# A change to a kernel

A Trainium2 kernel in Tile for eight cores. Each change is traced through the code before it is run; then its result is given, and at the end why.

## The inputs

From the reference program:

~~~python
D_MODEL = 1024
BATCH = 1
SEQ = 512
DEPTH = 2
GRID_W = 64
CTX_LEN = 256
RET_HEADS = 4
RET_DIM = 64
RET_W = RET_HEADS * RET_DIM
RET_CHUNK = 128
MLA_HEADS = 8
MLA_NOPE = 64
MLA_ROPE = 32
MLA_V = 64
MLA_Q_RANK = 256
MLA_KV_RANK = 128
MLA_W = MLA_HEADS * MLA_V
POOL_GROUPS = 4
POOL_WINDOWS = (2, 4, 8, 16)
POOL_W = D_MODEL - RET_W - MLA_W
POOL_GDIM = POOL_W // POOL_GROUPS
MIX_W = RET_W + MLA_W + POOL_W
IN_SIZES = (RET_W, RET_W, RET_W, RET_W, MLA_Q_RANK, MLA_KV_RANK, MLA_ROPE, POOL_W)
IN_W = sum(IN_SIZES)
D_FF = 4 * D_MODEL
Q_BLOCK = 128
ROPE_BASE = 10000.0
EPS = 1e-6
kernel_name = "hybrid_retention_mla_pool_dit"
_drawn_inputs = setup_float32
def setup_float32(seed: int = 0) -> dict:
    key = jax.random.key(0)
    ks = jax.random.split(key, 20)
    f32 = jnp.float32
    def nrm(k, shape, fan_in):
        return jax.random.normal(k, shape, f32) * (fan_in ** -0.5)
    def gain(k, shape):
        return 1.0 + 0.02 * jax.random.normal(k, shape, f32)
    base = 1.0 - 2.0 ** (-5.0 - jnp.arange(RET_HEADS, dtype=f32))
    logit = jnp.log(base) - jnp.log1p(-base)
    ret_decay_logit = jnp.broadcast_to(logit, (DEPTH, 2, RET_HEADS)) + 0.1 * jax.random.normal(ks[12], (DEPTH, 2, RET_HEADS), f32)
    return {
        "x": jax.random.normal(ks[0], (BATCH, SEQ, D_MODEL), f32),
        "c": jax.random.normal(ks[1], (BATCH, D_MODEL), f32),
        "ctx": jax.random.normal(ks[2], (BATCH, CTX_LEN, D_MODEL), f32),
        "c_ctx": jax.random.normal(ks[3], (D_MODEL,), f32),
        "w_ada": nrm(ks[4], (DEPTH, D_MODEL, 6 * D_MODEL), D_MODEL),
        "b_ada": 0.01 * jax.random.normal(ks[5], (DEPTH, 6 * D_MODEL), f32),
        "norm_mix": gain(ks[6], (DEPTH, D_MODEL)),
        "w_in": nrm(ks[7], (DEPTH, D_MODEL, IN_W), D_MODEL),
        "q_norm": gain(ks[8], (DEPTH, MLA_Q_RANK)),
        "w_uq": nrm(ks[9], (DEPTH, MLA_Q_RANK, MLA_HEADS * (MLA_NOPE + MLA_ROPE)), MLA_Q_RANK),
        "kv_norm": gain(ks[10], (DEPTH, MLA_KV_RANK)),
        "w_ukv": nrm(ks[11], (DEPTH, MLA_KV_RANK, MLA_HEADS * (MLA_NOPE + MLA_V)), MLA_KV_RANK),
        "ret_decay_logit": ret_decay_logit,
        "w_pool": nrm(ks[13], (DEPTH, POOL_GROUPS, POOL_GDIM, POOL_GDIM), POOL_GDIM),
        "pool_scale": 1.0 + 0.1 * jax.random.normal(ks[14], (DEPTH, POOL_W), f32),
        "w_out": nrm(ks[15], (DEPTH, MIX_W, D_MODEL), MIX_W),
        "norm_mlp": gain(ks[16], (DEPTH, D_MODEL)),
        "w_ff1": nrm(ks[17], (DEPTH, D_MODEL, D_FF), D_MODEL),
        "w_ff2": nrm(ks[18], (DEPTH, D_FF, D_MODEL), D_FF),
        "norm_final": gain(ks[19], (D_MODEL,)),
    }
def setup_float32(seed=0):
    import zlib
    import numpy as np
    out = dict(_drawn_inputs(seed))
    spreads = {}
    factors = {'norm_mix': 4.255, 'q_norm': 8.0, 'kv_norm': 8.0, 'norm_mlp': 2.839, 'norm_final': 2.899}
    for name, (base, spread) in spreads.items():
        noise = np.random.default_rng([zlib.crc32(name.encode()), seed]).standard_normal(out[name].shape)
        drawn = base * np.exp(spread * noise) if base else spread * noise
        out[name] = __import__('jax').numpy.asarray(drawn.astype(out[name].dtype))
    for name, factor in factors.items():
        out[name] = (out[name] * factor).astype(out[name].dtype)
    return out
def setup_inputs():
    return {k: jnp.asarray(v).astype(jnp.bfloat16) for k, v in setup_float32(0).items()}
~~~

## The kernel

This version passes the check below. Parts that the changes do not touch are left out, as marked.

~~~python
from contextlib import ExitStack
import numpy as np
import concourse.bass as bass
from concourse import mybir
from concourse.masks import make_identity
BF = mybir.dt.bfloat16
F32 = mybir.dt.float32
H16 = mybir.dt.float16
A = mybir.AluOpType
AF = mybir.ActivationFunctionType
X = mybir.AxisListType.X
EPS = 1e-6
# ... lines 13 to 31 left out
def _tables():
# ... lines 33 to 36 left out
    qk = np.concatenate([np.concatenate([c / 8, c], 0), np.concatenate([s / 8, s], 0)], 1)
# ... lines 38 to 43 left out
    perm = np.zeros((128, 128))
# ... lines 45 to 50 left out
        for length, n, off in ((512, 256, 0), (256, 128, 1024)):
# ... lines 52 to 64 left out
def kernel(tc, ins, outs):
    nc = tc.nc
    t_fin, t_qk, t_q, t_kpe, t_perm, t_band = _tables()
    d_qk = nc.inline_tensor(t_qk, name="tab_qk")
    d_q = nc.inline_tensor(t_q, name="tab_q")
    d_kpe = nc.inline_tensor(t_kpe, name="tab_kpe")
    d_perm = nc.inline_tensor(t_perm, name="tab_perm")
# ... lines 72 to 79 left out
    sb = es.enter_context(tc.sbuf_pool(name="sb", bufs=1))
    psa = es.enter_context(tc.psum_pool(name="psa", bufs=2))
    psb = es.enter_context(tc.psum_pool(name="psb", bufs=4))
    V, S, T, G, SP = nc.vector, nc.scalar, nc.tensor, nc.gpsimd, nc.sync
    sync_dep = mybir.DependencyInfo(mybir.DependencyClass.Sync, mybir.DependencyReason.DATA)
    pid = nc.partition_id()
    hf = pid // 4
    hd = pid % 4
    def after(i, *deps):
        for d in deps:
            tc.add_manual_dep(i.ins, d.ins.name, sync_dep, reason="pace")
        return i
    def pA():
        return psa.tile([128, 1024], F32, name="pA", tag="A")
    def pB():
        return psb.tile([128, 512], F32, name="pB", tag="B")
    def st(shape, dt, name, l=""):
        return sb.tile(shape, dt, name=f"{name}{l}", tag=name)
# ... lines 98 to 102 left out
    xt = sb.tile([96, 1024], BF, name="xt")
    wAg = sb.tile([128, 8, 256], BF, name="wAg")
    wAc = sb.tile([128, 8, 416], BF, name="wAc")
    wB = sb.tile([128, 8, 256], BF, name="wB")
# ... lines 107 to 111 left out
    tabqk = sb.tile([128, 1024], H16, name="tabqk")
    tabq = sb.tile([128, 512], H16, name="tabq")
    tabk = sb.tile([128, 64], H16, name="tabk")
    perm = sb.tile([128, 128], H16, name="perm")
# ... lines 116 to 118 left out
    pscale = sb.tile([128, 2], BF, name="pscale")
# ... lines 120 to 123 left out
        return SP.dma_start(out=wAc[:, k0:k1], in_=win(l)[:, k0:k1, 1024:1440])
    def load_wag(l):
        return SP.dma_start(out=wAg[:], in_=win(l)[:, :, 768:1024])
    def load_wb(l, c, src):
        return SP.dma_start(out=wB[:, :, c:c + 64], in_=win(l)[:, :, bass.ds(hd * 64 + src, 64)])
    def load_small(l):
        src = ins["w_uq"][l].rearrange("(k p) n -> p k n", p=128)
        a = SP.dma_start(out=wuq[:, :, 0:96], in_=src[:, :, bass.ds(pid * 96, 96)])
        b = SP.dma_start(out=wukv[:], in_=ins["w_ukv"][l, :, bass.ds(pid * 128, 128)])
        return a, b
    def load_wout(l, i):
        src = ins["w_out"][l]
        if i < 2:
            return SP.dma_start(out=wout[0:64, 4 * i:4 * i + 4, :], in_=src[256 + 256 * i:512 + 256 * i, :].rearrange("(r p) n -> p r n", p=64))
        off = hf * 768 if i == 2 else 768 - hf * 768
        return SP.dma_start(out=wout[64:128, 4 * i - 8:4 * i - 4, :], in_=src[bass.ds(off, 256), :].rearrange("(r p) n -> p r n", p=64))
    def load_w1(l, k0, k1):
        return SP.dma_start(out=w1[:, k0:k1, :], in_=ins["w_ff1"][l].rearrange("(k p) n -> p k n", p=128)[:, k0:k1, :])
    def load_w2(l, k0, k1):
        return SP.dma_start(out=w2[:, k0:k1, :], in_=ins["w_ff2"][l].rearrange("(k p) n -> p k n", p=128)[:, k0:k1, :])
    def load_ada(l, j0, j1):
        return SP.dma_start(out=ada[:, j0 * 1024:j1 * 1024], in_=ins["w_ada"][l, :, j0 * 1024:j1 * 1024])
    SP.dma_start(out=crow[0:1, :], in_=ins["c"][:, :])
    SP.dma_start(out=crow[1:2, :], in_=ins["c_ctx"][:].unsqueeze(0))
    load_ada(0, 0, 2)
    S.dma_start(out=xt[0:64, :], in_=ins["x"][0])
    S.dma_start(out=xt[64:96, :], in_=ins["ctx"][0])
    S.preload_act_table_set("natural_log_exp_and_others")
    SP.dma_start(out=hbase[:], in_=d_base[bass.ds(pid, 1)].rearrange("o p n -> (o p) n"))
    S.dma_start(out=dec[:], in_=ins["ret_decay_logit"][:, :, :].rearrange("l d h -> (l d h)").unsqueeze(0))
    SP.dma_start(out=rows1[0:96, :], in_=ins["b_ada"][:, :].rearrange("l (r p) -> (l r) p", p=128))
    SP.dma_start(out=rows1[96:112, :], in_=ins["norm_mix"][:, :].rearrange("l (r p) -> (l r) p", p=128))
    load_wac(0, 0, 4)
    SP.dma_start(out=rows1[112:128, :], in_=ins["norm_mlp"][:, :].rearrange("l (r p) -> (l r) p", p=128))
    SP.dma_start(out=rows2[0:8, :], in_=ins["norm_final"][:].rearrange("(r p) -> r p", p=128))
    SP.dma_start(out=rows2[8:12, :], in_=ins["q_norm"][:, :].rearrange("l (r p) -> (l r) p", p=128))
    SP.dma_start(out=rows2[12:14, :], in_=ins["kv_norm"][:, :])
# ... lines 161 to 164 left out
    ones = {}
    for n in (1024, 256, 128, 64):
        ones[n] = sb.tile([128, 128], BF, name=f"ones{n}")
# ... lines 168 to 171 left out
    vv = sb.tile([128, 6, 128], H16, name="vv")
    hL = sb.tile([128, 8, 512], H16, name="hL")
# ... lines 174 to 177 left out
    mixr = [sb.tile([128, 8, t], H16, name=f"mixr{t}") for t in (96, 64)]
    LATP = ((0, 3), (3, 6), (6, 8))
    CTXP = ((0, 4), (4, 8))
    ffrL = [sb.tile([128, 8, (b - a) * 64], H16, name=f"ffrL{a}") for a, b in LATP]
    ffrC = [sb.tile([128, 8, (b - a) * 32], H16, name=f"ffrC{a}") for a, b in CTXP]
    modg = [sb.tile([128, 8, n], F32, name=f"modg{i}") for i, n in enumerate((32, 64, 96))]
# ... lines 184 to 197 left out
    def send(dst, src, repeat=None, rearrange=None, sync=None, sizes=None):
        s = sems.pop(0)
        inc = cc.remote_dma_broadcast_einops(dst, src, remote_sem=s, repeat=repeat, rearrange=rearrange, sizes=sizes)
        trig = cc.last_trigger
        cc.wait_inc(s, inc, acquire=[dst if sync is None else sync])
        return trig
# ... lines 204 to 210 left out
    nfin = cT[:, 128:136]
# ... lines 212 to 219 left out
    def mods_send(j0, j1, dst):
        p = pB()
        n = (j1 - j0) * 16
        for m in range(j0 * 8, j1 * 8):
            o = (m - j0 * 8) * 2
            T.matmul(p[:, o:o + 2], lhsT=ada[:, m * 128:(m + 1) * 128], rhs=scb[:], start=True, stop=True)
        ms = st([128, n], F32, f"ms{n}")
        ms_inst.append(V.tensor_copy(ms[:], p[:, 0:n]))
        return send(dst[:], ms[:], repeat="R p f -> S p R f")
# ... lines 229 to 240 left out
    TT = (64, 32)
    C0 = (0, 64)
    x = [sb.tile([128, 8, n], F32, name=f"x{n}") for n in TT]
    xg = [sb.tile([128, 8, n], F32, name=f"xg{n}") for n in TT]
    sq = [sb.tile([128, 8, n], BF, name=f"sq{n}") for n in TT]
    h = [sb.tile([128, 8, n], H16, name=f"h{n}") for n in TT]
    def build_lg():
        pd = pB()
        T.matmul(pd[:, 0:16], lhsT=one_row[:], rhs=dec[:], start=True, stop=True)
        V.tensor_copy(dsel[:].unsqueeze(2), pd[:, 0:16].rearrange("p (a h) -> p a h", h=4)[:, :, bass.ds(hd, 1)])
        S.activation(dab[:], dsel[:], AF.Abs)
        S.activation(dab[:], dab[:], AF.Exp, scale=-1.0)
        S.activation(dab[:], dab[:], AF.Ln, bias=1.0)
    def build_lg2():
        V.scalar_tensor_tensor(lg[:], dsel[:], 0.0, dab[:], A.min, A.subtract)
        V.tensor_scalar(nlg[:], lg[:], -1.0, None, A.mult)
        V.tensor_scalar(lgb[:], lg[:], hbase[:, 0:1], None, A.mult)
        lgb1 = lgb[:].rearrange("p (l d) -> p l d", d=2)[:, :, 1]
        V.tensor_scalar(lgb1, lgb1, -1.0, None, A.mult)
# ... lines 260 to 263 left out
    lgb = sb.tile([128, 4], F32, name="lgb")
    dpos = sb.tile([128, 1280], H16, name="dpos")
    def build_pos(op, dst):
        for lo, hi, c in ((0, 1024, 0), (1024, 1280, 1)):
            V.tensor_scalar(dst[:, lo:hi], io[:, lo:hi], hbase[:, c:c + 1], 0.0, A.add, op)
    D = [sb.tile([128, 1792], H16, name="D")] * 2
    E1 = sb.tile([128, 1280], H16, name="E1")
    E2 = sb.tile([128, 1280], H16, name="E2")
    E3 = sb.tile([128, 1024], H16, name="E3")
    def decay_exp_a(l):
        n = 1280 if l == 0 else 1024
        S.activation(E1[:, 0:n], dpos[:, 0:n], AF.Exp, scale=lg[:, 2 * l:2 * l + 1])
        S.activation(E2[:, 0:n], io[:, 0:n], AF.Exp, scale=nlg[:, 2 * l + 1:2 * l + 2])
# ... lines 277 to 287 stand in the diff
    for g in range(2):
        S.copy(x[g][:], px[:, :, C0[g]:C0[g] + TT[g]])
    for g in range(2):
# ... lines 291 to 296 stand in the diff
        for k in range(8):
            T.matmul(pn[:, C0[g]:C0[g] + TT[g]], lhsT=ones[1024][:], rhs=sq[g][:, k, :], start=k == 0, stop=k == 7)
    r0 = st([128, 96], F32, "rn")
    S.activation(r0[:], pn[:, 0:96], AF.Ln, bias=eps[:])
    S.activation(r0[:], r0[:], AF.Exp, scale=-0.5)
    T.transpose(pt[:, 0:128], rows1[:], ident[:])
    T.transpose(pt[:, 128:142], rows2[:], ident[0:14, 0:14])
    S.copy(cT[:, 0:142], pt[:, 0:142])
# ... lines 305 to 318 stand in the diff
        S.activation(r[:], pn[:, o:o + TT[g]], AF.Ln, bias=eps[:])
        S.activation(r[:], r[:], AF.Exp, scale=-0.5)
        return r
    def norm_apply(r, g, k0, k1, shift):
        shp = [128, k1 - k0, TT[g]]
        V.tensor_tensor(xg[g][:, k0:k1], xg[g][:, k0:k1], r[:].unsqueeze(1).to_broadcast(shp), A.mult)
        V.tensor_tensor(h[g][:, k0:k1], xg[g][:, k0:k1], shift[:, k0:k1, g:g + 1].to_broadcast(shp), A.add)
        dst = (hL, hC)[g]
        return send_tok(dst[:, k0:k1], h[g][:, k0:k1])
    silug = sb.tile([128, 4, 96], H16, name="silug")
    def prep_weights(l):
        wk2 = st([128, 8, 64], BF, "wk2", l)
        V.tensor_copy(wk2[:, :, 0:32], wAc[:, :, 384:416])
        V.tensor_copy(wk2[:, :, 32:48], wAc[:, :, 400:416])
        V.tensor_copy(wk2[:, :, 48:64], wAc[:, :, 384:400])
        return wk2
    def prep_uq():
        V.tensor_copy(wuq[:, :, 96:112], wuq[:, :, 80:96])
        V.tensor_copy(wuq[:, :, 112:128], wuq[:, :, 64:80])
    def prep_v(l):
        wvm = st([128, 8], F32, "wvm", l)
        V.tensor_reduce(wvm[:], wB[:, :, 128:192], axis=X, op=A.add)
        V.tensor_scalar(wvm[:], wvm[:], 1.0 / 64.0, None, A.mult)
        wvu = st([128, 8, 128], H16, "wvu", l)
        V.tensor_tensor(wvu[:, :, 0:64], wB[:, :, 128:192], wvm[:].unsqueeze(2).to_broadcast([128, 8, 64]), A.subtract)
        G.tensor_copy(wvu[:, :, 64:128], wB[:, :, 192:256])
        return wvu
    kt_inst = []
    def own_stage(l, g, wk2):
        n = TT[g]
        ms = (2,) if l == 1 and g == 1 else (2, 0, 1)
        pc = pB()
# ... lines 351 to 366 left out
        if g == 0:
            kt = st([128, 64], F32, "kt", l)
            kt_inst.append(V.tensor_tensor(kt[64:128, :], pk[0:64, 0:64], tabk[64:128, :], A.mult))
            V.tensor_tensor(kpx[64:96, :], kt[64:96, :], kt[96:128, :], A.add)
        else:
            V.tensor_copy(kpx[64:96, :], pk[0:32, 0:n])
        rc = st([128, 2, n], F32, f"rc{n}", l)
        q0 = 0 if m0 == 0 else 1
        S.activation(rc[:, q0:2], p2[:, 0:128].rearrange("p (m t) -> p m t", t=64)[:, q0:2, 0:n], AF.Ln, bias=eps[:])
        S.activation(rc[:, q0:2], rc[:, q0:2], AF.Exp, scale=-0.5)
        cn = st([128, 3, n], H16, f"cn{n}", l)
        for m in ms:
            gcol = 136 + 2 * l + m if m < 2 else 140 + l
            V.scalar_tensor_tensor(cn[:, m], pcv[:, m], cT[:, gcol:gcol + 1], rc[:, m // 2], A.mult, A.mult)
        dst = (cL, cC)[g]
        send_tok(dst[:, m0:3], cn[:, m0:3])
        kd = kf[64:96, 0:512] if g == 0 else kf[64:96, 512:768]
        return send(kd.rearrange("p (r t) -> p r t", r=8), kpx[64:96, :], repeat="R p f -> S p R f", sync=kd)
    def gate_stage(l):
        pg = pB()
        for i in range(2):
            for g in range(2 - l):
                for k in range(8):
                    T.matmul(pg[:, i * 128 + C0[g]:i * 128 + C0[g] + TT[g]], lhsT=wAg[:, k, i * 128:i * 128 + 128], rhs=h[g][:, k, :], start=k == 0, stop=k == 7)
        Tq = 96 if l == 0 else 64
        pgv = pg[:, 0:256].rearrange("p (i t) -> p i t", t=128)[:, :, 0:Tq]
        sg_ = st([128, 2, 96], F32, "sg", l)
        sg = sg_[:, :, 0:Tq]
        S.activation(sg, pgv, AF.Exp, scale=-1.0)
        S.activation(sg, sg, AF.Ln, bias=1.0)
        S.activation(sg, sg, AF.Exp, scale=-1.0)
        sv = silug[64:128, :, 0:Tq].rearrange("p (i e) t -> p e i t", e=2)
        for e in range(2):
            V.tensor_tensor(sv[:, e], pgv[e * 64:e * 64 + 64], sg[e * 64:e * 64 + 64], A.mult)
# ... lines 401 to 424 stand in the diff
            T.matmul(qk[:, 0:256], lhsT=wB[:, k, 0:128], rhs=hC[:, k, :], start=k == 0, stop=k == 7)
        S.copy(M.kh[:, 512:768], qk[64:128, 0:256])
        if M.l == 0:
            S.mul(M.qh[:, 256:384], qk[0:64, bass.ds(hf * 128, 128)], 0.125)
    def v_proj(M, t0, t1):
        vu = pB()
        for t in range(t0, t1):
            for k in range(8):
                lt = hL[:, k, t * 128:t * 128 + 128] if t < 4 else hC[:, k, t * 128 - 512:t * 128 - 384]
                T.matmul(vu[:, (t - t0) * 128:(t - t0) * 128 + 128], lhsT=lt, rhs=M.wvu[:, k, :], start=k == 0, stop=k == 7)
        S.copy(M.vus[:, t0:t1], vu[:, 0:(t1 - t0) * 128].rearrange("p (a b) -> p a b", b=128))
    def mla_lat(M):
        l = M.l
        qa = pB()
        for m in range(2):
            T.matmul(qa[:], lhsT=wuq[:, m, :], rhs=cL[:, m, :], start=m == 0, stop=m == 1)
        kn = pB()
        T.matmul(kn[0:64, :], lhsT=wukv[:, 0:64], rhs=cL[:, 2, :], start=True, stop=True)
        pv = pB()
        for t in range(4):
            T.matmul(pv[:, t * 64:t * 64 + 64], lhsT=cL[:, 2, t * 128:t * 128 + 128], rhs=wukv[:, 64:128], start=True, stop=True)
        M.qf = st([128, 768], H16, "qf", l)
        qt = st([128, 512], F32, "qt", l)
        S.mul(M.qf[0:64, 0:512], qa[0:64, :], qscale)
        V.tensor_tensor(qt[64:128, :], qa[64:128, :], tabq[64:128, :], A.mult)
        V.tensor_tensor(M.qf[64:96, 0:512], qt[64:96, :], qt[96:128, :], A.add)
        S.copy(kf[0:64, 0:512], kn[0:64, :])
        S.copy(vv[:, 0:4, 0:64], pv[:, 0:256].rearrange("p (a b) -> p a b", b=64))
    def mla_ctx(M):
        kn = pB()
# ... lines 455 to 461 left out
        pv = pB()
# ... lines 463 to 465 left out
    def pool_stage(M):
        l = M.l
        n = 384 if l == 0 else 256
        pp = pB()
        for t in range(4):
            T.matmul(pp[0:64, 0:256], lhsT=M.vus[:, t, 64:128], rhs=band[:, t * 256:t * 256 + 256], start=t == 0, stop=t == 3)
        if l == 0:
            for t in range(2):
                T.matmul(pp[0:64, 256:384], lhsT=M.vus[:, 4 + t, 64:128], rhs=band[:, 1024 + t * 128:1152 + t * 128], start=t == 0, stop=t == 1)
        pls = st([64, 384], H16, "pls", l)
        S.copy(pls[:, 0:n], pp[0:64, 0:n])
        M.pls = pls
    def pool_out(M):
        l = M.l
        n = 384 if l == 0 else 256
        py = pB()
        T.matmul(py[64:128, 0:n], lhsT=wpool[:, l, :], rhs=M.pls[:, 0:n], start=True, stop=True)
        V.tensor_scalar(M.mix[64:128, bass.ds(4 - hf * 4, 4), 0:64], py[64:128, 0:256].rearrange("p (r t) -> p r t", t=64), pscf[64:128, l:l + 1], None, A.mult)
        if l == 0:
            V.tensor_scalar(M.mix[64:128, bass.ds(4 - hf * 4, 4), 64:96], py[64:128, 256:384].rearrange("p (r t) -> p r t", t=32), pscf[64:128, l:l + 1], None, A.mult)
    def scores(M, t):
        s = pA()
        lq = M.qf[0:96, t * 128:t * 128 + 128]
        if t < 4:
            T.matmul(s[:, 0:512], lhsT=lq, rhs=kf[0:96, 0:512], start=True, stop=True)
            T.matmul(s[:, 512:768], lhsT=lq, rhs=kf[0:96, 512:768], start=True, stop=True)
        else:
            T.matmul(s[:, 0:256], lhsT=lq, rhs=kf[0:96, 512:768], start=True, stop=True)
        n = 768 if t < 4 else 256
        V.tensor_reduce(mxz[:, t, 96:97], s[:, 0:n], axis=X, op=A.max)
    def max_row(M, i):
        p = pB()
        for u in range(2):
            T.matmul(p[0:97, u * 128:u * 128 + 128], lhsT=mxz[:, 2 * i + u, :], rhs=ident[:], start=True, stop=True)
        S.mul(M.qf[96:97, i * 256:i * 256 + 256], p[96:97, 0:256], -1.0)
    def probs(M, i, jp):
        p = pB()
        for u in range(2):
            j = 2 * jp + u
# ... lines 505 to 533 stand in the diff
            for u in range(2):
                t = 2 * i + u
                T.matmul(s[:, u * 256:u * 256 + 256], lhsT=M.kh[:, t * 128:t * 128 + 128], rhs=M.qh[:, 0:256], start=True, stop=True)
            V.tensor_tensor(M.SA[:, i * 512:i * 512 + 512], s[:], D[M.l][:, i * 512:i * 512 + 512], A.mult)
        else:
            for u in range(2):
                T.matmul(s[:, u * 128:u * 128 + 128], lhsT=M.kh[:, 512 + u * 128:640 + u * 128], rhs=M.qh[:, 256:384], start=True, stop=True)
            V.tensor_tensor(M.SA[:, 1536:1792], s[:, 0:256], D[M.l][:, 1536:1792], A.mult)
    def ret_pv(M):
        L0 = M.l == 0
        M.pr = pr = pB()
        for t in range(6):
            T.matmul(pr[64:128, 0:256], lhsT=M.vus[:, t, 0:64], rhs=M.SA[:, t * 256:t * 256 + 256], start=t == 0, stop=t == 5)
        if L0:
            for t in range(2):
                T.matmul(pr[64:128, 256:384], lhsT=M.vus[:, 4 + t, 0:64], rhs=M.SA[:, 1536 + t * 128:1664 + t * 128], start=t == 0, stop=t == 1)
        n = 384 if L0 else 256
        M.sqr = st([128, 384], BF, "sqr", M.l)
        S.activation(M.sqr[64:128, 0:n], pr[64:128, 0:n], AF.Square)
    def ret_out(M):
        L0 = M.l == 0
        n = 384 if L0 else 256
        pw = pB()
        T.matmul(pw[64:128, 0:n], lhsT=ones[64][64:128, 0:64], rhs=M.sqr[64:128, 0:n], start=True, stop=True)
        rr = st([128, 384], F32, "rr", M.l)
        S.activation(rr[64:128, 0:n], pw[64:128, 0:n], AF.Ln, bias=eps[64:128])
        S.activation(rr[64:128, 0:n], rr[64:128, 0:n], AF.Exp, scale=-0.5)
        mix, pr = M.mix, M.pr
        V.tensor_tensor(mix[64:128, bass.ds(hf * 4, 4), 0:64], pr[64:128, 0:256].rearrange("p (r t) -> p r t", t=64), rr[64:128, 0:256].rearrange("p (r t) -> p r t", t=64), A.mult)
        if L0:
            V.tensor_tensor(mix[64:128, bass.ds(hf * 4, 4), 64:96], pr[64:128, 256:384].rearrange("p (r t) -> p r t", t=32), rr[64:128, 256:384].rearrange("p (r t) -> p r t", t=32), A.mult)
    def new_mix(l):
        M = Mix()
        M.l = l
# ... lines 568 to 626 stand in the diff
        gs = (0, 1) if L0 else (0,)
        mr = mixr[l]
        V.tensor_tensor(mr[64:128, bass.ds(hf * 4, 4), :], mr[64:128, bass.ds(hf * 4, 4), :], silug[64:128, :, 0:Tq], A.mult)
# ... lines 630 to 636 stand in the diff
                m = 2 * mp + u
                for r in range(8):
                    T.matmul(po[:, u * 128:u * 128 + Tq], lhsT=wout[:, r, m * 128:m * 128 + 128], rhs=mr[:, r, :], start=r == 0, stop=r == 7)
            for g in gs:
                for u in range(2):
                    m = 2 * mp + u
                    V.scalar_tensor_tensor(x[g][:, m], po[:, u * 128 + C0[g]:u * 128 + C0[g] + TT[g]], modf[l][:, 2, m, g:g + 1], x[g][:, m], A.mult, A.add)
            if mp:
                tail(mp - 1)
        tail(3)
        r = norm_rstd(pn, 0)
        sh = modf[l][:, 3]
        norm_apply(r, 0, 0, 4, sh)
        norm_apply(r, 0, 4, 8, sh)
        if L0:
            r = norm_rstd(pn, 1, off=512)
            norm_apply(r, 1, 0, 8, sh)
    def relu2(act, m, c, p):
        S.activation(act[:, m, c], p, AF.Relu, scale=1.0 / 16.0)
        V.tensor_tensor(act[:, m, c], act[:, m, c], act[:, m, c], A.mult)
    def w1_piece(act, m, g):
        p = pB()
        n, src, c = (512, hL, slice(0, 512)) if g == 0 else (256, hC, slice(512, 768))
        for k in range(8):
            T.matmul(p[:, 0:n], lhsT=w1[:, k, m * 128:m * 128 + 128], rhs=src[:, k, :], start=k == 0, stop=k == 7)
        relu2(act, m, c, p[:, 0:n])
    def w1_lat(act):
        pa = pA()
        for k in range(8):
            for m in range(2):
                T.matmul(pa[:, m * 512:m * 512 + 512], lhsT=w1[:, k, m * 128:m * 128 + 128], rhs=hL[:, k, :], start=k == 0, stop=k == 7)
        for m in range(2):
            relu2(act, m, slice(0, 512), pa[:, m * 512:m * 512 + 512])
        w1_piece(act, 2, 0)
        w1_piece(act, 3, 0)
    def w2_piece(rhs, n, m, dst, scale, alt):
        p = pB()
        for k in range(4):
            T.matmul(p[:, 0:n], lhsT=w2[:, k, m * 128:m * 128 + 128], rhs=rhs(k), start=k == 0, stop=k == 3)
        pv = p[:, 0:n].rearrange("p (r t) -> p r t", r=8)
        if alt:
            V.tensor_scalar(dst, pv, scale, None, A.mult)
        else:
            S.activation(dst, pv, AF.Copy, scale=scale)
    def ff_send(dst, src):
        return send(dst, src.rearrange("p r m t -> p r (m t)"), rearrange="R p S f -> S p R f")
    def ff_reduce(fr, g, a, b, n, tok):
        pz = pA()
        for r in range(8):
            T.matmul(pz[:, 0:(b - a) * n], lhsT=ident[:], rhs=fr[:, r, :], start=r == 0, stop=r == 7)
        xv = x[g][:, a:b, tok:tok + n]
        V.tensor_tensor(xv, pz[:, 0:(b - a) * n].rearrange("p (m t) -> p m t", t=n), xv, A.add)
    def scale2(l):
        g2s = st([128, 8, 2], F32, "g2s", l)
        V.tensor_scalar(g2s[:], modf[l][:, 5], 256.0, None, A.mult)
        return g2s
    def ffn0(g2s, gain, wk2):
        act = st([128, 4, 768], H16, "act", 0)
# ... lines 695 to 700 stand in the diff
        fsC = [st([128, 8, b - a, 32], H16, f"fsC{a}") for a, b in CTXP]
        pi = 0
        for m in range(8):
            a, b = LATP[pi]
            w2_piece(lambda k: act[:, k, 0:512], 512, m, fsL[pi][:, :, m - a], g2s[:, m, 0:1], m % 2)
# ... lines 706 to 713 stand in the diff
                after(d, trig_l)
# ... lines 715 to 755 stand in the diff
            V.tensor_tensor(av, av, av, A.mult)
        pa = pA()
        for k in range(8):
            for m in range(2):
                T.matmul(pa[:, m * 512:m * 512 + 512], lhsT=w1[:, k, m * 128:m * 128 + 128], rhs=hL[:, k, :], start=k == 0, stop=k == 7)
        for m in range(2):
            relu1(m, pa[:, m * 512:m * 512 + 512])
        for m in (2, 3):
            p = pB()
# ... lines 765 to 781 stand in the diff
        def w2t(j, hh):
            p = pB()
            for k in range(4):
                T.matmul(p[:], lhsT=act[:, k, j * 128:j * 128 + 128], rhs=w2[:, k, hh * 512:hh * 512 + 512], start=k == 0, stop=k == 3)
            if hh == 0:
                S.copy(fs[j][:, 0:512], p[:])
            else:
                V.tensor_copy(fs[j][:, 512:1024], p[:])
                send(fr[j], fs[j][:], rearrange="R (S t) f -> S (R t) f", sizes={"t": 16})
        def red(j):
            z = pA()
            for b in range(8):
                T.matmul(z[:, 0:128], lhsT=sel[:, 112 - 16 * b:240 - 16 * b], rhs=fr[j][:, b * 128:b * 128 + 128], start=b == 0, stop=b == 7)
            y = xt_[j]
            t = st([128, 128], F32, f"zt{j % 2}")
            V.tensor_tensor(t[:], z[:, 0:128], g2t[:], A.mult)
            V.tensor_tensor(y[:], t[:], y[:], A.add)
            ss = st([128, 1], F32, f"ss{j}")
            s2 = st([128, 128], F32, f"s2{j % 2}")
            S.activation(s2[:], y[:], AF.Square, accum_out=ss[:])
            V.tensor_tensor(y[:], y[:], nft[:], A.mult)
            zs[j] = ss
        def fin(j):
            z = pA()
            T.matmul(z[:, 0:1], lhsT=avg[:], rhs=zs[j][:], start=True, stop=True)
            r = st([128, 1], F32, f"rf{j}")
            S.activation(r[:], z[:, 0:1], AF.Ln, bias=eps[:])
            S.activation(r[:], r[:], AF.Exp, scale=-0.5)
            fo = st([128, 128], BF, f"fo{j}")
            V.tensor_scalar(fo[:], xt_[j][:], r[:], None, A.mult)
            send(ofin[j], fo[:], repeat="R (b t) c -> S (R t) b c", sizes={"t": 16})
# ... lines 813 to 829 left out
        for j in range(4):
            eng = SP if j % 2 == 0 else S
            eng.dma_start(out=ov[j], in_=wout[:, j, :])
    pscf = sb.tile([128, 2], F32, name="pscf")
    mods_recv(0, 0, 2, modg[0])
    gain1 = make_gain(0, 1, 96, "gain1_0")
    trig_h = None
    for k0, k1, g in ((0, 4, 0), (4, 8, 0), (0, 8, 1)):
        shp = [128, k1 - k0, TT[g]]
        V.tensor_tensor(xg[g][:, k0:k1], xg[g][:, k0:k1], gain1[:, k0:k1, g:g + 1].to_broadcast(shp), A.mult)
        V.tensor_tensor(h[g][:, k0:k1], xg[g][:, k0:k1], modf[0][:, 0, k0:k1, g:g + 1].to_broadcast(shp), A.add)
        if g == 0:
            t_ = send_tok(hL[:, k0:k1], h[0][:, k0:k1])
            trig_h = trig_h or t_
# ... lines 844 to 866 stand in the diff
    SP.dma_start(out=band[:], in_=d_band[bass.ds(pid, 1)].rearrange("o p n -> (o p) n"))
    for l in range(2):
        SP.dma_start(out=pscale[64:128, l:l + 1], in_=ins["pool_scale"][l, bass.ds(hd * 64, 64)].unsqueeze(1))
        SP.dma_start(out=wpool[:, l, :], in_=ins["w_pool"][l, bass.ds(hd, 1)].rearrange("o p n -> (o p) n"))
    load_wag(0)
# ... lines 872 to 912 stand in the diff
    wk2 = prep_weights(1)
    prep_uq()
    M, trig = ffn0(scale2(0), gain1, wk2)
# ... lines 916 to 922 stand in the diff
    ffn1()
    es.close()
~~~

## The check

Each version is built for the chip and then run in the instruction-level simulator with its race detector on. The run must end, and the outputs must be finite and agree with the reference within bounds. A version can fail by a data race, a semaphore race, a deadlock, NaN or inf, wrong values, a read of memory that it has not written, or a refusal by the build. The simulator fills memory that was never written with NaN and refuses most reads of bytes that still belong to an earlier tile. Tile gives a tile its slot at its first write; tiles of one tag take their slots in the order in which the code first writes them, while other ready work may be reordered; a deadlock over slots is found when the kernel is built. The race detector takes semaphore waits and drains, with what follows from them, as order. Queue order serves between TensorE's matmuls and transposes, except in the row-tile case below; on another engine it does not order a compute instruction's write after an earlier compute instruction's read, whatever the distance. It also counts as data races, when nothing orders them, two engines on one PSUM bank and 32-partition quadrant, reads included; two matmuls from different row tiles of one tiling mode into one bank and quadrant; and two Pool instructions in which different Q7 cores both read or both write the same 16 partitions, the cores being counted from each operand's start partition. A wait on an engine's compute instruction covers its earlier compute instructions. Most reads of SBUF or PSUM bytes last written under another tensor's name are refused, padding included.

## Change 1, to the kernel above

~~~diff
--- before.py
+++ after.py
@@ -277,11 +277,12 @@
     def decay_exp_b(l):
         S.activation(E3[:, 0:512], iof[:], AF.Exp, scale=lg[:, 2 * l:2 * l + 1], bias=lgb[:, 2 * l:2 * l + 1])
         S.activation(E3[:, 512:1024], iob[:], AF.Exp, scale=lg[:, 2 * l + 1:2 * l + 2], bias=lgb[:, 2 * l + 1:2 * l + 2])
-    def decay_mul(l, eng):
-        eng.tensor_tensor(D[l][:, 0:1024], E1[:, 0:1024], E2[:, 0:1024], A.mult)
+    def decay_mul(l):
+        G.tensor_tensor(D[l][:, 0:1024], E1[:, 0:1024], E2[:, 0:1024], A.mult)
         if l == 0:
-            eng.tensor_tensor(D[l][:, 1536:1792], E1[:, 1024:1280], E2[:, 1024:1280], A.mult)
-        eng.tensor_tensor(D[l][:, 1024:1536], E3[:, 0:512], E3[:, 512:1024], A.add)
+            G.tensor_tensor(D[l][:, 1536:1792], E1[:, 1024:1280], E2[:, 1024:1280], A.mult)
+    def decay_add(l):
+        G.tensor_tensor(D[l][:, 1024:1536], E3[:, 0:512], E3[:, 512:1024], A.add)
     px = psb.tile([128, 8, 96], BF, name="px", tag="B")
     for k in range(8):
         T.transpose(px[:, k, :], xt[:, k * 128:(k + 1) * 128], ident[0:96, 0:96])
@@ -291,6 +292,8 @@
         S.activation(sq[g][:], x[g][:], AF.Square)
     mods_send(0, 2, modg[0])
     after(load_wac(0, 4, 8), ms_inst[0])
+    load_wb(0, 0, 0)
+    load_wb(0, 64, 256)
     SP.dma_start(out=tabk[64:128, :], in_=d_kpe[bass.ds(pid, 1)].rearrange("o p n -> (o p) n"))
     pn = pB()
     for g in range(2):
@@ -305,14 +308,13 @@
     for g in range(2):
         c = slice(C0[g], C0[g] + TT[g])
         V.tensor_tensor(xg[g][:], x[g][:], r0[:, c].unsqueeze(1).to_broadcast([128, 8, TT[g]]), A.mult)
-    def norm_piece(pn, g, k0, k1, gain, eng=None, off=None):
+    def norm_sq(g, k0, k1, gain):
+        S.activation(sq[g][:, k0:k1], x[g][:, k0:k1], AF.Square)
+        V.tensor_tensor(xg[g][:, k0:k1], x[g][:, k0:k1], gain[:, k0:k1, g:g + 1].to_broadcast([128, k1 - k0, TT[g]]), A.mult)
+    def norm_sum(pn, g, k0, k1, off=None):
         o = C0[g] if off is None else off
-        c = slice(o, o + TT[g])
-        S.activation(sq[g][:, k0:k1], x[g][:, k0:k1], AF.Square)
-        if gain is not None:
-            (eng or V).tensor_tensor(xg[g][:, k0:k1], x[g][:, k0:k1], gain[:, k0:k1, g:g + 1].to_broadcast([128, k1 - k0, TT[g]]), A.mult)
         for k in range(k0, k1):
-            T.matmul(pn[:, c], lhsT=ones[1024][:], rhs=sq[g][:, k, :], start=k == 0, stop=k == 7)
+            T.matmul(pn[:, o:o + TT[g]], lhsT=ones[1024][:], rhs=sq[g][:, k, :], start=k == 0, stop=k == 7)
     def norm_rstd(pn, g, off=None):
         o = C0[g] if off is None else off
         r = st([128, TT[g]], F32, f"rn{g}")
@@ -401,24 +403,27 @@
     qscale = 96.0 ** -0.5
     class Mix:
         pass
-    def qk_lat(M):
+    def qk_lat(M, parts=((0, 8),), mid=None):
         l = M.l
         qk = pB()
-        for k in range(8):
-            T.matmul(qk[:], lhsT=wB[:, k, 0:128], rhs=hL[:, k, :], start=k == 0, stop=k == 7)
+        for i, (k0, k1) in enumerate(parts):
+            if i:
+                mid()
+            for k in range(k0, k1):
+                T.matmul(qk[:], lhsT=wB[:, k, 0:128], rhs=hL[:, k, :], start=k == 0, stop=k == 7)
         M.qks = st([128, 512], H16, "qks", l)
         S.copy(M.qks[:], qk[:])
-        M.rt1 = st([128, 512], H16, "rt1", l)
-        V.tensor_tensor(M.rt1[:], M.qks[:], tabqk[:, 0:512], A.mult)
         M.qh = st([64, 384], H16, "qh", l)
         M.kh = st([64, 768], H16, "kh", l)
     def qk_rope(M):
         pp = pB()
         T.matmul(pp[:], lhsT=perm[:], rhs=M.qks[:], start=True, stop=True)
+        rt1 = st([128, 512], H16, "rt1", M.l)
         rt2 = st([128, 512], H16, "rt2", M.l)
+        V.tensor_tensor(rt1[:], M.qks[:], tabqk[:, 0:512], A.mult)
         V.tensor_tensor(rt2[:], pp[:], tabqk[:, 512:1024], A.mult)
-        V.tensor_tensor(M.qh[:, 0:256], M.rt1[0:64, bass.ds(hf * 256, 256)], rt2[0:64, bass.ds(hf * 256, 256)], A.add)
-        V.tensor_tensor(M.kh[:, 0:512], M.rt1[64:128, :], rt2[64:128, :], A.add)
+        V.tensor_tensor(M.qh[:, 0:256], rt1[0:64, bass.ds(hf * 256, 256)], rt2[0:64, bass.ds(hf * 256, 256)], A.add)
+        V.tensor_tensor(M.kh[:, 0:512], rt1[64:128, :], rt2[64:128, :], A.add)
     def qk_ctx(M):
         qk = pB()
         for k in range(8):
@@ -505,29 +510,27 @@
             T.matmul(p[:, u * 256:u * 256 + 256], lhsT=kf[0:97, j * 128:j * 128 + 128], rhs=M.qf[0:97, i * 256:i * 256 + 256], start=True, stop=True)
         pv = p[:].rearrange("p (u q) -> p u q", u=2)
         if i < 2:
-            S.activation(M.PT[:, 2 * jp:2 * jp + 2, i * 256:i * 256 + 256], pv, AF.Exp)
+            S.activation(M.PT[i][:, 2 * jp:2 * jp + 2, :], pv, AF.Exp)
         else:
             S.activation(M.PTc[:], pv, AF.Exp)
     def pv_mm(M, i):
-        c = slice(i * 256, i * 256 + 256)
-        po = M.po[:, 512 * i:512 * i + 256] if i < 2 else pB()[:, 0:256]
-        M.pos[i] = po
+        po = M.pos[i] = (pA() if i < 2 else pB())[:, 0:256]
         if i < 2:
             for t in range(6):
-                T.matmul(po, lhsT=vv[:, t, :], rhs=M.PT[:, t, c], start=t == 0, stop=t == 5)
+                T.matmul(po, lhsT=vv[:, t, :], rhs=M.PT[i][:, t, :], start=t == 0, stop=t == 5)
         else:
             for t in range(2):
                 T.matmul(po, lhsT=vv[:, 4 + t, :], rhs=M.PTc[:, t, :], start=t == 0, stop=t == 1)
     def pv_out(M, i):
-        c = slice(i * 256, i * 256 + 256)
         po = M.pos[i]
-        S.activation(M.rl[64:128, c], po[64:128], AF.Ln)
-        S.activation(M.rl[64:128, c], M.rl[64:128, c], AF.Exp, scale=-1.0)
+        rl = M.rl[i][64:128, :]
+        S.activation(rl, po[64:128], AF.Ln)
+        S.activation(rl, rl, AF.Exp, scale=-1.0)
         if i < 2:
             dst, n = M.mix[0:64, 4 * i:4 * i + 4, 0:64], 64
         else:
             dst, n = M.mix[0:64, :, 64:96], 32
-        V.tensor_tensor(dst, po[0:64].rearrange("p (r t) -> p r t", t=n), M.rl[64:128, c].rearrange("p (r t) -> p r t", t=n), A.mult)
+        V.tensor_tensor(dst, po[0:64].rearrange("p (r t) -> p r t", t=n), rl.rearrange("p (r t) -> p r t", t=n), A.mult)
     def ret_scores(M, i):
         s = pB()
         if i < 3:
@@ -568,59 +571,76 @@
         M.pos = {}
         M.mix = st([128, 8, 96 if l == 0 else 64], H16, f"mix{l}")
         M.vus = st([128, 6, 128], H16, "vus", l)
-        M.PT = st([128, 6, 512], H16, "PT", l)
+        M.PT = [st([128, 6, 256], H16, f"PT{i}", l) for i in range(2)]
         M.PTc = st([128, 2, 256], H16, "PTc", l) if l == 0 else None
         M.SA = st([128, 1792], H16, "SA", l)
-        M.rl = st([128, 768], F32, "rl", l)
+        M.rl = [st([128, 256], F32, f"rl{i}", l) for i in range(3 - l)]
         return M
-    def attend(M, early, mid1, mid2, late):
-        l = M.l
-        L0 = l == 0
+    def attend0(M, early, mid1, mid2, late):
         scores(M, 0)
         scores(M, 1)
         early()
-        v_proj(M, 0, 2)
         max_row(M, 0)
         scores(M, 2)
         for jp in range(3):
             probs(M, 0, jp)
         scores(M, 3)
+        v_proj(M, 0, 2)
         v_proj(M, 2, 4)
-        qk_ctx(M)
         max_row(M, 1)
-        ret_scores(M, 0)
+        scores(M, 4)
         for jp in range(3):
             probs(M, 1, jp)
+        scores(M, 5)
+        qk_ctx(M)
+        ret_scores(M, 0)
+        max_row(M, 2)
         ret_scores(M, 1)
+        probs(M, 2, 2)
         v_proj(M, 4, 6)
+        pv_mm(M, 0)
         ret_scores(M, 2)
-        if L0:
-            scores(M, 4)
-            scores(M, 5)
-            ret_scores(M, 3)
+        ret_scores(M, 3)
         mid1()
+        pv_out(M, 0)
+        pv_mm(M, 1)
         pool_stage(M)
-        M.po = pA()
+        pv_out(M, 1)
+        ret_pv(M)
+        pv_mm(M, 2)
+        pool_out(M)
+        ret_out(M)
+        pv_out(M, 2)
+        trig = send(mixr[0][:], M.mix[:], rearrange="R p S f -> S p R f")
+        res = mid2()
+        gate_stage(0)
+        late()
+        return trig, res
+    def attend1(M):
+        scores(M, 0)
+        scores(M, 1)
+        qk_ctx(M)
+        max_row(M, 0)
+        scores(M, 2)
+        for jp in range(3):
+            probs(M, 0, jp)
+        scores(M, 3)
+        ret_scores(M, 0)
+        v_proj(M, 4, 6)
+        max_row(M, 1)
+        ret_scores(M, 1)
+        for jp in range(3):
+            probs(M, 1, jp)
+        ret_scores(M, 2)
+        pool_stage(M)
         pv_mm(M, 0)
         ret_pv(M)
         pv_out(M, 0)
-        if L0:
-            max_row(M, 2)
         pool_out(M)
         pv_mm(M, 1)
         ret_out(M)
-        if L0:
-            probs(M, 2, 2)
         pv_out(M, 1)
-        if L0:
-            pv_mm(M, 2)
-            pv_out(M, 2)
-        trig = send(mixr[l][:], M.mix[:], rearrange="R p S f -> S p R f")
-        res = mid2()
-        if L0:
-            gate_stage(l)
-        late()
-        return trig, res
+        return send(mixr[1][:], M.mix[:], rearrange="R p S f -> S p R f")
     def out_proj(l, gain2):
         L0 = l == 0
         Tq = 96 if L0 else 64
@@ -630,7 +650,8 @@
         pn = pA()
         def tail(mp):
             for g in gs:
-                norm_piece(pn, g, 2 * mp, 2 * mp + 2, gain2, off=512 * g)
+                norm_sq(g, 2 * mp, 2 * mp + 2, gain2)
+                norm_sum(pn, g, 2 * mp, 2 * mp + 2, off=512 * g)
         for mp in range(4):
             po = pB()
             for u in range(2):
@@ -695,6 +716,9 @@
         decay_exp_a(1)
         decay_exp_b(1)
         M = new_mix(1)
+        M.wvu = prep_v(1)
+        decay_mul(1)
+        decay_add(1)
         w1_lat(act)
         w1_piece(act, 0, 1)
         fsL = [st([128, 8, b - a, 64], H16, f"fsL{a}") for a, b in LATP]
@@ -706,8 +730,6 @@
             if m == b - 1:
                 trig_l = ff_send(ffrL[pi][:], fsL[pi][:])
                 pi += 1
-        M.wvu = prep_v(1)
-        decay_mul(1, V)
         for i in range(4):
             d = load_wout(1, i)
             if i == 0:
@@ -715,41 +737,63 @@
         cin = lambda k: act[:, k, 512:768]
         def ctx_w2(m):
             q = m // 4
-            w2_piece(cin, 256, m, fsC[q][:, :, m - 4 * q], g2s[:, m, 1:2], m % 2)
+            w2_piece(cin, 256, m, fsC[q][:, :, m - 4 * q], g2s[:, m, 1:2], False)
             if m % 4 == 3:
                 ff_send(ffrC[q][:], fsC[q][:])
         ff_reduce(ffrL[0], 0, 0, 3, 64, 0)
         w1_piece(act, 1, 1)
         ff_reduce(ffrL[1], 0, 3, 6, 64, 0)
         w1_piece(act, 2, 1)
+        norm_sq(0, 0, 3, gain)
+        w1_piece(act, 3, 1)
+        norm_sq(0, 3, 6, gain)
+        ff_reduce(ffrL[2], 0, 6, 8, 64, 0)
         pn = pB()
-        norm_piece(pn, 0, 0, 3, gain)
-        w1_piece(act, 3, 1)
-        norm_piece(pn, 0, 3, 6, gain)
-        ff_reduce(ffrL[2], 0, 6, 8, 64, 0)
         ctx_w2(0)
+        norm_sum(pn, 0, 0, 3)
+        norm_sum(pn, 0, 3, 6)
+        norm_sq(0, 6, 8, gain)
         ctx_w2(1)
-        norm_piece(pn, 0, 6, 8, gain)
+        norm_sum(pn, 0, 6, 8)
         r = norm_rstd(pn, 0)
+        ctx_w2(2)
+        ctx_w2(3)
         sh = modf[1][:, 0]
         norm_apply(r, 0, 0, 4, sh)
         norm_apply(r, 0, 4, 8, sh)
-        for m in range(2, 8):
+        for m in range(4, 8):
             ctx_w2(m)
         own_stage(1, 0, wk2)
         ff_reduce(ffrC[0], 1, 0, 4, 32, 0)
-        qk_lat(M)
-        ff_reduce(ffrC[1], 1, 4, 8, 32, 0)
-        norm_piece(pn, 1, 0, 8, gain)
+        norm_sq(1, 0, 4, gain)
+        def mid():
+            ff_reduce(ffrC[1], 1, 4, 8, 32, 0)
+            norm_sum(pn, 1, 0, 4)
+            norm_sq(1, 4, 8, gain)
+        qk_lat(M, ((0, 4), (4, 8)), mid)
+        norm_sum(pn, 1, 4, 8)
         r = norm_rstd(pn, 1)
         norm_apply(r, 1, 0, 8, sh)
         mla_lat(M)
+        trig = own_stage(1, 1, wk2)
         qk_rope(M)
+        v_proj(M, 0, 2)
+        v_proj(M, 2, 4)
         gate_stage(1)
-        trig = own_stage(1, 1, wk2)
         return M, trig
     def ffn1():
         act = st([128, 4, 768], H16, "act", 1)
+        def flip(src, name):
+            tmp = sb.tile([128, 8, 16], F32, name=f"{name}f", tag=f"flip{len(name) % 2}")
+            V.tensor_copy(tmp[:], src)
+            p = pB()
+            T.transpose(p[:, 0:128], tmp[:].rearrange("p k t -> p (k t)"), ident32[:])
+            dst = sb.tile([128, 128], F32, name=name)
+            S.copy(dst[:], p[:, 0:128])
+            return dst
+        xt_ = [flip(x[0][:, :, 16 * j:16 * j + 16], f"xt{j}") for j in range(4)]
+        g2t = flip(g2r[:].unsqueeze(2).to_broadcast([128, 8, 16]), "g2t")
+        nft = flip(nfin.unsqueeze(2).to_broadcast([128, 8, 16]), "nft")
         def relu1(m, p):
             av = act[:, m, 0:512]
             S.activation(av.rearrange("p (j s t) -> p s j t", j=4, s=8), p.rearrange("p (s j t) -> p s j t", s=8, j=4), AF.Relu, scale=1.0 / 16.0)
@@ -765,17 +809,6 @@
             for k in range(8):
                 T.matmul(p[:], lhsT=w1[:, k, m * 128:m * 128 + 128], rhs=hL[:, k, :], start=k == 0, stop=k == 7)
             relu1(m, p[:])
-        def flip(src, name):
-            tmp = sb.tile([128, 8, 16], F32, name=f"{name}f", tag=f"flip{len(name) % 2}")
-            V.tensor_copy(tmp[:], src)
-            p = pB()
-            T.transpose(p[:, 0:128], tmp[:].rearrange("p k t -> p (k t)"), ident32[:])
-            dst = sb.tile([128, 128], F32, name=name)
-            S.copy(dst[:], p[:, 0:128])
-            return dst
-        xt_ = [flip(x[0][:, :, 16 * j:16 * j + 16], f"xt{j}") for j in range(4)]
-        g2t = flip(g2r[:].unsqueeze(2).to_broadcast([128, 8, 16]), "g2t")
-        nft = flip(nfin.unsqueeze(2).to_broadcast([128, 8, 16]), "nft")
         fs = [sb.tile([128, 1024], H16, name=f"fsF{j}", tag=("fsL0", "fsL3", "fsL6", "fsC0")[j]) for j in range(4)]
         fr = [t[:].rearrange("p r f -> p (r f)")[:, 0:1024] for t in (ffrL[0], ffrL[1], ffrL[2], ffrC[0])]
         zs = {}
@@ -844,23 +877,24 @@
     wk2 = prep_weights(0)
     after(load_small(0)[0], trig_h)
     SP.dma_start(out=tabq[64:128, :], in_=d_q[:, :])
+    SP.dma_start(out=perm[:], in_=d_perm[:, :])
+    SP.dma_start(out=tabqk[:], in_=d_qk[:, :])
     build_lg()
     build_pos(A.max, dpos)
-    trig_c = own_stage(0, 0, wk2)
-    trig_c2 = own_stage(0, 1, wk2)
-    prep_uq()
     build_lg2()
     build_pos(A.min, io)
-    after(load_wb(0, 0, 0), kt_inst[0])
-    load_wb(0, 64, 256)
-    SP.dma_start(out=perm[:], in_=d_perm[:, :])
-    SP.dma_start(out=tabqk[:], in_=d_qk[:, :])
-    load_wb(0, 128, 512)
+    trig_c = own_stage(0, 0, wk2)
+    after(load_wb(0, 128, 512), kt_inst[0])
     load_wb(0, 192, 1440)
+    own_stage(0, 1, wk2)
+    prep_uq()
+    decay_exp_a(0)
     M = new_mix(0)
+    qk_lat(M)
     mla_lat(M)
     mla_ctx(M)
-    M.wvu = prep_v(0)
+    decay_exp_b(0)
+    decay_mul(0)
     trig_hc = send_tok(hC[:], h[1][:])
     load_ada(0, 2, 4)
     load_ada(0, 4, 6)
@@ -872,41 +906,39 @@
     load_wac(1, 0, 8)
     for i in range(4):
         load_wout(0, i)
-    def qk0():
-        qk_lat(M)
-        decay_exp_a(0)
-        decay_exp_b(0)
+    def v0():
+        V.tensor_copy(pscf[64:128, :], pscale[64:128, :])
+        M.wvu = prep_v(0)
+        decay_add(0)
         qk_rope(M)
-        decay_mul(0, V)
-    def late0():
-        mods_send(0, 6, modg[2])
     sel = sb.tile([128, 240], H16, name="sel")
     avg = sb.tile([128, 128], F32, name="avg")
     ident32 = sb.tile([128, 128], F32, name="ident32")
+    def late0():
+        mods_send(0, 6, modg[2])
     def mods0():
-        V.tensor_copy(pscf[64:128, :], pscale[64:128, :])
         mods_send(2, 6, modg[1])
         load_ada(1, 0, 6)
     def mods0b():
         mods_recv(0, 2, 6, modg[1])
         return make_gain(0, 4, 112, "gain2_0")
-    trig_mix, gain2 = attend(M, qk0, mods0, mods0b, late0)
+    trig_mix, gain2 = attend0(M, v0, mods0, mods0b, late0)
     for k in range(4):
         d = load_w1(0, 2 * k, 2 * k + 2)
         if k == 0:
             after(d, trig_mix)
+    load_small(1)
+    load_wb(1, 0, 0)
+    load_wb(1, 64, 256)
+    load_wb(1, 128, 512)
+    load_wb(1, 192, 1440)
+    load_wag(1)
     out_proj(0, gain2)
     after(load_w2(0, 0, 2), cc.last_trigger)
     SP.dma_start(out=sel[:], in_=d_sel[:, :])
     SP.dma_start(out=avg[:], in_=d_avg[:, :])
     G.tensor_copy(ident32[:], ident[:])
     load_w2(0, 2, 4)
-    load_small(1)
-    load_wag(1)
-    load_wb(1, 0, 0)
-    load_wb(1, 64, 256)
-    load_wb(1, 128, 512)
-    load_wb(1, 192, 1440)
     mods_recv(1, 0, 6, modg[2])
     gain1 = make_gain(1, 1, 104, "gain1_1")
     gain2 = make_gain(1, 4, 120, "gain2_1")
@@ -916,7 +948,7 @@
     after(load_w1(1, 0, 8), trig)
     load_w2(1, 0, 4)
     mla_ctx(M)
-    attend(M, lambda: None, lambda: None, lambda: None, lambda: None)
+    attend1(M)
     g2r = sb.tile([128, 8], F32, name="g2r")
     V.tensor_scalar(g2r[:], modf[1][:, 5, :, 0], 256.0, None, A.mult)
     out_proj(1, gain2)
~~~

### Trace

1. Hunks in order.
- `decay_mul` moves to `G`; the 1024:1536 piece of `D` becomes `decay_add`.
- Two `load_wb(0, …)` DMAs into `wB` move up.
- `norm_piece` splits into `norm_sq` (`sq`, `xg`) and `norm_sum` (`pn`).
- `qk_lat` gains `parts`/`mid`; `rt1` moves into `qk_rope`.
- `PT` becomes `PT0`/`PT1` and `rl` becomes `rl0..2`; the shared `M.po` becomes one tag-A tile per `pv_mm` with i < 2.
- `attend` becomes `attend0`/`attend1`, reordered.
- `ffn0` is reordered: `prep_v(1)` and the decay product come earlier, `own_stage(1, 1)` precedes `qk_rope`, and `v_proj` 0–3 sit inside it.
- `flip` moves to the head of `ffn1`.
- The prologue is reordered, and layer 1 loads of `wuq`, `wukv`, `wB`, `wAg` precede `out_proj(0)`.

2. Are the Pool operands legal? `G.tensor_tensor(D[l][:, 0:1024], E1[:, 0:1024], E2[:, 0:1024], A.mult)` has three SBUF fp16 tiles; the Trainium skill's GPSIMD page bars only PSUM. All start at partition 0, so core k serves 16k..16k+15 in each, and no two cores meet on a partition group. The DVE port contention costs time only.

3. Is `D` complete before `ret_scores`? Layer 0 order: `build_lg`, `build_pos(A.max, dpos)`, `build_lg2`, `build_pos(A.min, io)`, `decay_exp_a(0)`, `decay_exp_b(0)`, `decay_mul(0)`, and `decay_add(0)` in `v0`. `dpos` is taken from `io` before `io` is overwritten in place, as needed. `ret_scores` 0 and 1 read columns 0:1024, 2 reads 1024:1536, 3 reads 1536:1792; all four pieces are written before `early()` returns. Layer 1 shares the tile: `decay_mul(1)` comes in the code after the layer 0 `ret_scores`, so Tile sees a write after V's reads and adds the wait. `iof`/`iob` are built in left-out lines.

4. `wB` timing. `load_wb(0, 0, 0)` and `(0, 64, 256)` fill columns 0:128, which `qk_lat(M)` reads; columns 128:256 come after `own_stage(0, 0)`, whose append makes `kt_inst[0]` exist. `prep_v(0)` reads them in `v0`, later. The layer 1 loads follow `attend0`, which holds `qk_ctx` and `v0`, the last layer 0 readers. `wuq`'s readers (`prep_uq`, `mla_lat`, `mla_ctx`) and `wAg`'s (`gate_stage(0)`) also lie ahead of their new loads. `wvu` for layer 1 is first written after `v_proj(M, 4, 6)` of layer 0 in code.

5. New names in `attend0`. `M.wvu` is set by `v0` inside `early()`, before `v_proj(M, 0, 2)`. `pscf` is copied there too, after the `pscale` DMAs in code, and `pool_out` reads it later. `scores(4)` and `scores(5)` fill `mxz` entries 4 and 5 before `max_row(M, 2)`, which writes `qf[96:97, 512:768]` before `probs(M, 2, 2)` with j = 4, 5. `qk_rope` supplies `kh[:, 0:512]` before `ret_scores(0)`; `qk_ctx` supplies 512:768 before `ret_scores(2)`. `ret_pv` finds `vus` 0–5 and all of `SA`. Every read has its writer.

6. `PT` shapes: `M.PT[i][:, 2 * jp:2 * jp + 2, :]` is [128, 2, 256], equal to `pv`. For jp = 0, 1, 2 all six t are covered before `pv_mm(i)`. Layer 1 has two `rl` tiles and calls only i = 0, 1. Bytes: 2 × 3072 for 6144, and 3 × 1024 for 3072; no growth.

7. Can the PSUM tags deadlock in `attend0`? Tag A: six `scores` tiles each end at their `tensor_reduce`; then `pv_mm(0)` and `pv_mm(1)` take two slots, each ended by its own `pv_out`. Tag B: the worst stretch holds `pr` (to `ret_out`), `po` of i = 2, `py`, `pw`: four tiles for four slots, and `pp` ends at `pls`. `gate_stage` afterwards waits for tiles whose readers need nothing from it. No cycle. In `attend1`, `pr`, `py` and `pw` make three.

8. Tag B in `ffn0`. `pn` is first written after `ctx_w2(0)` and lives until `norm_rstd(pn, 1)`. The old order also kept it open over `own_stage(1, 0)`, whose allocations are partly in left-out lines, so the pressure there does not rise. `qk` is opened afterwards and kept over `mid()`. Does `mid()` need a B slot while both are held? Its `ff_reduce` uses `pA()` and its `norm_sum` writes the existing `pn`, so no new B tile.

9. Accumulation groups. `qk_lat` with parts (0,4) and (4,8) has k = 0 start, k = 7 stop; the matmuls between go to other banks, so its bits survive. In `pn`, group g = 0 at columns 0:64 runs 0–2, 3–5, 6–7, and is read by `norm_rstd(pn, 0)`. Only then does `norm_sum(pn, 1, 0, 4)` start at 64:96: its first_mm clears bits of the whole bank but not data, and g = 0 is finished. In `out_proj`, `off=512 * g` separates the two open groups by bank. This closes.

10. Norm dataflow. `norm_sq(0, 0, 3)` follows reduction of 0–2, `norm_sq(0, 3, 6)` of 3–5, `norm_sq(0, 6, 8)` of 6–7. For g = 1, 0–3 follow `ffrC[0]`, 4–7 follow `ffrC[1]`. Each `norm_sum` comes after its `sq` slice. Values are as before.

11. Might a peer overwrite a buffer still being read? A peer sends layer 1 `hL` after all three `ffrL` pieces arrive, and those are made from `act`, after every layer 0 `hL` read. `hC` in `out_proj(0)` is sent after all `mixr` arrive; this core's `mix` needs `kh` and `vus`, so `qk_ctx` and `v_proj(4, 6)` are done. Layer 1 `hC` needs both `ffrC`, made after the ctx `w1_piece` calls. `cC` and `kf` in layer 1 come later still. Send counts per layer are unchanged: two `own_stage` calls, one mix, the same `mods_send` calls. Semaphore popping itself is unprinted.

12. Engine queues: Pool's `decay_add(0)` waits on ScalarE, which may wait on peers' `cL`; their `own_stage` sends precede it in the same program, so no loop. SP's early layer 1 loads wait for readers that need no later SP load.

13. `flip` in `ffn1` reads `x[0]` after `out_proj(1)`, `g2r` written before it, and `ident32` from before `ffn0`. The six temporaries share `flip1` in sequence, each released by its transpose.

14. `rt1`: written and read inside `qk_rope`; `qks` and `tabqk` precede it. `ctx_w2` with `False` takes the ScalarE path that even m already used, with a [128, 1] fp32 scale.

15. Weighing: no fault found. The riskiest access is the earlier overwrite of `wB` and `D` for layer 1, closed by their layer 0 readers all standing in `attend0`, ahead of `load_wb(1, 0, 0)` and `decay_mul(1)`. Residual doubt lies in slots of the left-out `own_stage` lines. The forecast is a pass.

Verdict before the run: it passes the check (chance of passing: 86 in 100).

### Result

The version passed the check.

## Why change 1 passed

A near version read memory that it had not written, or went out of bounds:

~~~text
concourse.bass_interp.WorkerFailure: Worker process crashed during simulation: 1 (exit code 1), 2 (exit code 1), 3 (exit code 1), 4 (exit code 1), 5 (exit code 1), 6 (exit code 1), 7 (exit code 1), 8 (exit code 1)
Worker 1 raised RuntimeError: Attempt to read data for sbuf tensor pscf_290 (id: 81) accessed memory that's uninitialized
(The other workers' errors are in this exception's `raised`, and on stderr.)
~~~

From that version to this one:

~~~diff
--- before.py
+++ after.py
@@ -602,4 +602,5 @@
         ret_scores(M, 2)
         ret_scores(M, 3)
+        mid1()
         pv_out(M, 0)
         pv_mm(M, 1)
@@ -610,5 +611,4 @@
         pool_out(M)
         ret_out(M)
-        mid1()
         pv_out(M, 2)
         trig = send(mixr[0][:], M.mix[:], rearrange="R p S f -> S p R f")
@@ -908,4 +908,5 @@
         load_wout(0, i)
     def v0():
+        V.tensor_copy(pscf[64:128, :], pscale[64:128, :])
         M.wvu = prep_v(0)
         decay_add(0)
@@ -917,5 +918,4 @@
         mods_send(0, 6, modg[2])
     def mods0():
-        V.tensor_copy(pscf[64:128, :], pscale[64:128, :])
         mods_send(2, 6, modg[1])
         load_ada(1, 0, 6)
~~~

The place where this could most easily have broken is the new order in `attend0`, where `pool_out(M)` stands among the other stages and scales by `pscf[64:128, l:l + 1]`. `pscf` is allocated without a write; the only printed write is `V.tensor_copy(pscf[64:128, :], pscale[64:128, :])`.

In the passing version that copy is the first line of `v0`, which `attend0` calls as `early()` right after `scores(M, 1)`. `pool_out(M)` comes much later in the code, so Tile records a write before the read and orders the two.

The near version kept the copy in `mods0` and called `mid1()` after `pool_out(M)` and `ret_out(M)`. Its layer 0 read of `pscf` then preceded every write in code order, so no dependency could make it wait. The message names exactly that tensor: `pscf_290` "accessed memory that's uninitialized". The rule, from the message and the check, is that most reads of bytes never written are refused, this one of `pscf` among them.

This version makes two moves: the copy goes into `v0`, and `mid1()` goes ahead of `pool_out(M)`. By the code either one alone would put the write first (not run separately).

The change's other early uses hold likewise: `M.wvu` is set in `v0` before `v_proj(M, 0, 2)`, and `qk_rope(M)` fills `kh` before `ret_scores(M, 0)`.

On a chip. No chip run of this version is shown, and a pass in the simulator leaves that open.

The trace in hindsight. The forecast was right. Step 5 decided it: "`pscf` is copied there too, after the `pscale` DMAs in code, and `pool_out` reads it later." The near version's failure is the loss of just that order. The last step ranked the overwrite of `wB` and `D` as riskiest instead, so the place where a near version broke was closed but not singled out.

Step 7 overcounts the tiles that must be held in "Tag B: the worst stretch holds `pr` (to `ret_out`), `po` of i = 2, `py`, `pw`: four tiles". `py` is read only inside `pool_out`, ahead of `pw`'s first write in `ret_out`, so three must be held at once. The same holds for "In `attend1`, `pr`, `py` and `pw` make three": two must be held. No deadlock follows either way.

Step 11 is false in "Semaphore popping itself is unprinted": `send` prints `s = sems.pop(0)`, and only the making of `sems` is left out. Its "`cC` and `kf` in layer 1 come later still" fails for columns 0:512 of `kf`: `own_stage(1, 0, wk2)` sends them ahead of the layer 1 `hC`, though still after every core's layer 0 `mix`. Step 15 is false in "their layer 0 readers all standing in `attend0`": `qk_lat(M)` reads `wB` in the prologue, which is earlier still, so the order holds.

Steps 3, 8 and 11 leaned on left-out lines; the pass settles step 8's slot doubt at build.

To carry over. When stages are reordered or a callback is moved, find the one write of each small constant tile, such as `pscf`, and check that it still precedes the first read in code order, since Tile draws a dependency only on a write already traced.
